# A change to a kernel

A Trainium2 kernel in Tile. Each change is traced through the code before it is run; then its result is given, and at the end why.

## The inputs

From the reference program:

~~~python
D_MODEL = 1024
BATCH = 1
SEQ = 1024
DEPTH = 1
DEC_BATCH = 8
DEC_SEQ = 4
PAST_LEN = 512
PAGE_SIZE = 128
A_HEADS = 8
A_HEAD_DIM = 64
A_WIDTH = A_HEADS * A_HEAD_DIM
Q_BLOCK = 128
B_HEADS = 4
B_HEAD_DIM = 128
B_WIDTH = B_HEADS * B_HEAD_DIM
CONV_W = 4
MLSTM_CHUNK = 64
D_FF = 4 * D_MODEL
N_MOD = 6
RMS_EPS = 1e-6
NEG_INF = -1e30
kernel_name = 'fox_mlstm_hybrid_step'
_drawn_inputs = setup_inputs
def setup_inputs(seed: int = 0) -> dict:
    key = jax.random.key(seed)
    ks = jax.random.split(key, 32)
    f32 = jnp.float32
    n_pages = PAST_LEN // PAGE_SIZE
    n_used = DEC_BATCH * n_pages
    n_phys = n_used + n_used // 4
    n_in = _n_in()
    def nrm(k, shape, s):
        return jax.random.normal(k, shape, f32) * s
    page_table = jax.random.permutation(ks[0], n_phys)[:n_used].reshape(DEC_BATCH, n_pages).astype(jnp.int32)
    return {
        'x_prompt': nrm(ks[1], (BATCH, SEQ, D_MODEL), 1.0),
        'x_sample': nrm(ks[2], (DEC_BATCH, DEC_SEQ, D_MODEL), 1.0),
        'cache_k': nrm(ks[3], (DEPTH, n_phys, PAGE_SIZE, A_HEADS, A_HEAD_DIM), 1.0),
        'cache_v': nrm(ks[4], (DEPTH, n_phys, PAGE_SIZE, A_HEADS, A_HEAD_DIM), 1.0),
        'cache_logf': jax.nn.log_sigmoid(2.0 + nrm(ks[5], (DEPTH, n_phys, PAGE_SIZE, A_HEADS), 1.0)),
        'page_table': page_table,
        'state_C': nrm(ks[6], (DEPTH, DEC_BATCH, B_HEADS, B_HEAD_DIM, B_HEAD_DIM), 0.3),
        'state_n': nrm(ks[7], (DEPTH, DEC_BATCH, B_HEADS, B_HEAD_DIM), 0.3),
        'state_m': nrm(ks[8], (DEPTH, DEC_BATCH, B_HEADS), 1.0),
        'state_conv': nrm(ks[9], (DEPTH, DEC_BATCH, CONV_W - 1, 2 * B_WIDTH), 1.0),
        'c_prompt': nrm(ks[10], (BATCH, D_MODEL), 1.0),
        'c_sample': nrm(ks[11], (DEC_BATCH, D_MODEL), 1.0),
        'w_ada': nrm(ks[12], (DEPTH, D_MODEL, N_MOD * D_MODEL), 0.5 * D_MODEL ** -0.5),
        'b_ada': nrm(ks[13], (DEPTH, N_MOD * D_MODEL), 0.02),
        'g_pre_mix': 1.0 + nrm(ks[14], (DEPTH, D_MODEL), 0.02),
        'g_post_mix': 1.0 + nrm(ks[15], (DEPTH, D_MODEL), 0.02),
        'g_pre_mlp': 1.0 + nrm(ks[16], (DEPTH, D_MODEL), 0.02),
        'g_post_mlp': 1.0 + nrm(ks[17], (DEPTH, D_MODEL), 0.02),
        'w_in': nrm(ks[18], (DEPTH, D_MODEL, n_in), D_MODEL ** -0.5),
        'b_fox_f': 2.0 + nrm(ks[19], (DEPTH, A_HEADS), 0.5),
        'b_ml_i': nrm(ks[20], (DEPTH, B_HEADS), 0.1),
        'b_ml_f': jnp.linspace(3.0, 6.0, B_HEADS, dtype=f32)[None, :] + nrm(ks[21], (DEPTH, B_HEADS), 0.1),
        'conv_w': nrm(ks[22], (DEPTH, CONV_W, 2 * B_WIDTH), CONV_W ** -0.5),
        'conv_b': nrm(ks[23], (DEPTH, 2 * B_WIDTH), 0.02),
        'w_proj_a': nrm(ks[24], (DEPTH, A_WIDTH, D_MODEL), A_WIDTH ** -0.5),
        'w_proj_b': nrm(ks[25], (DEPTH, B_WIDTH, D_MODEL), B_WIDTH ** -0.5),
        'w_out': nrm(ks[26], (DEPTH, D_MODEL, D_MODEL), D_MODEL ** -0.5),
        'w_up': nrm(ks[27], (DEPTH, D_MODEL, D_FF), D_MODEL ** -0.5),
        'w_down': nrm(ks[28], (DEPTH, D_FF, D_MODEL), D_FF ** -0.5),
    }
def setup_inputs(seed=0):
    import zlib
    import numpy as np
    out = dict(_drawn_inputs(seed))
    spreads = {}
    factors = {'cache_logf': 2.725, 'g_post_mix': 22.652, 'g_pre_mlp': 96.44, 'g_post_mlp': 114.016}
    for name, (base, spread) in spreads.items():
        noise = np.random.default_rng([zlib.crc32(name.encode()), seed]).standard_normal(out[name].shape)
        drawn = base * np.exp(spread * noise) if base else spread * noise
        out[name] = __import__('jax').numpy.asarray(drawn.astype(out[name].dtype))
    for name, factor in factors.items():
        out[name] = (out[name] * factor).astype(out[name].dtype)
    return out
~~~

## The kernel

This version passes the check below. Parts that the changes do not touch are left out, as marked.

~~~python
# ... lines 1 to 3 stand in the diff
from concourse import mybir
from concourse.masks import make_identity
from concourse._compat import with_exitstack
F32 = mybir.dt.float32
F32R = mybir.dt.float32r
BF16 = mybir.dt.bfloat16
I32 = mybir.dt.int32
U32 = mybir.dt.uint32
AF = mybir.ActivationFunctionType
ALU = mybir.AluOpType
PSUM = bass.MemoryType.PSUM
DRAM = bass.MemoryType.DRAM
P = 128
D = 1024
NP = 1024
NB = 8
TD = 4
ND = NB * TD
T = NP + ND
CH = ((0, 352), (352, 704), (704, 1056))
TQ = 264
# ... lines 25 to 33 stand in the diff
X_AT = (0, 1, 1, 1, 0, 0, 0, 6)
GW = 7
EV = ((1, 3),) * 3
CMF = (0,)
RP = (1, 3, 5, 7)
HAT = {5: (0,)}
HO = ((0, 0), (1, 0), (0, 1), (1, 1), (0, 2), (1, 2))
AW = 2
AH, AD = 8, 64
BH, BD = 4, 128
PAST = 512
PAGES = 4
KEYS = PAST + ND
FF = 4096
# ... lines 48 to 58 left out
def _mark(nc, label):
    pass
@with_exitstack
def hybrid_kernel(ctx: ExitStack, tc: tile.TileContext, ins, outs):
    nc = tc.nc
    pe, act, dve, pool, sp = nc.tensor, nc.scalar, nc.vector, nc.gpsimd, nc.sync
    uid = [0]
    def tl(pl, shape, dt=F32, tag=None, bufs=None):
        uid[0] += 1
        tag = tag or f"u{uid[0]}"
        kw = {} if bufs is None else {"bufs": bufs}
        return pl.tile(list(shape), dt, name=f"{tag}_{uid[0]}", tag=tag, **kw)
    @contextmanager
    def prio(name):
        off = PRI.get(name, 0)
        tc.cur_priority += off
        yield
# ... lines 76 to 79 left out
    def f(ap):
        return ap.bitcast(F32)
    def bc(ap, n):
        return ap.broadcast_to(list(ap.shape[:-1]) + [n])
    def tok_tiles(a, b):
        return [(t0, min(t0 + P, b)) for t0 in range(a, b, P)]
    def dram_rows(pr, sm_, t0, t1):
        m = min(max(t0, NP), t1)
        out = [(0, m - t0, pr[t0:m])] if t0 < NP else []
        if t1 > NP:
            out.append((m - t0, t1 - t0, sm_[m - NP:t1 - NP]))
        return out
    x_p = ins["x_prompt"].rearrange("a s d -> (a s) d")
    x_s = ins["x_sample"].rearrange("b t d -> (b t) d")
    ck = ins["cache_k"].rearrange("l n (q i) h d -> (l n q) (i h d)", i=2)
    cv = ins["cache_v"].rearrange("l n (q i) h d -> (l n q) (i h d)", i=2)
    clf = ins["cache_logf"].rearrange("l n (q i) h -> (l n q) (i h)", i=4)
    w_ada = ins["w_ada"].rearrange("l k c -> (l k) c")
    w_in = ins["w_in"].rearrange("l k c -> (l k) c")
    w_pa = ins["w_proj_a"].rearrange("l k c -> (l k) c")
    w_pb = ins["w_proj_b"].rearrange("l k c -> (l k) c")
    w_out = ins["w_out"].rearrange("l k c -> (l k) c")
    w_up = ins["w_up"].rearrange("l k c -> (l k) c")
    w_dn = ins["w_down"].rearrange("l k c -> (l k) c")
# ... lines 104 to 119 left out
    cst = ctx.enter_context(tc.tile_pool(name="cst", bufs=1))
    dr = ctx.enter_context(tc.tile_pool(name="dr", bufs=1, space=DRAM))
    ps = ctx.enter_context(tc.tile_pool(name="ps", bufs=1, space=PSUM))
    work = ExitStack()
    wp = work.enter_context(tc.tile_pool(name="wp", bufs=2))
    fp_ = work.enter_context(tc.tile_pool(name="fp", bufs=1))
    hps = ExitStack()
    hp = hps.enter_context(tc.tile_pool(name="hp", bufs=1, side="right"))
    big = work.enter_context(tc.tile_pool(name="big", bufs=1))
    def slot(role, shape, dt=F32):
        uid[0] += 1
        n, w = {"Pt": (3, KEYS * 2), "PT": (2, T)}.get(role, (1, T))
        t = big.tile([P, w], dt, name=f"{role}_{uid[0]}", tag=role, bufs=n)
# ... lines 133 to 138 left out
        elif len(shape) == 4:
# ... lines 140 to 142 left out
    def bank(tag):
        return tl(ps, [P, 512], F32, "ps_" + tag, PSB[tag])
    _mark(nc, "ada1")
    c9 = slot("KL", [9, D])
    sp.dma_start(c9[0:1], ins["c_prompt"])
    sp.dma_start(c9[1:9], ins["c_sample"])
    ttl = [t for a, b in CH for t in tok_tiles(a, b)]
    def load_x(i):
        xt = slot(("QA", "QB", "KA", "KB", "VA", "VB", "vT", "Pt", "Pt")[i], [P, D])
        for r0, r1, src in dram_rows(x_p, x_s, *ttl[i]):
            sp.dma_start(xt[r0:r1], src)
# ... lines 154 to 156 left out
    def load_ada(i):
        s_, q, kh = ada_piece(i)
        c0 = s_ * D + q * 512
        src = w_ada[kh * 512:(kh + 1) * 512, c0:c0 + 512].rearrange("(k p) c -> p k c", p=P)
        if i < 6:
            wr = f(tl(hp, [P, 8, 352], F32R, "Xh" if i < 3 else "Xl", 3)).rearrange("p a b -> p (a b)")[:, 0:2048].rearrange("p (k c) -> p k c", c=512)
            sp.dma_start(wr, src)
            return [wr[:, k] for k in range(4)]
        wr = []
        for h_ in range(2):
            t = f(tl(wp, [P, 2, 512], F32R, "wh" if i == 6 else "wl", NW))
            sp.dma_start(t, src[:, 2 * h_:2 * h_ + 2])
            wr += [t[:, 0], t[:, 1]]
        return wr
# ... lines 171 to 203 left out
    g_c = {n: prm[:, 48 + 8 * i:56 + 8 * i] for i, n in enumerate(("pre_mix", "post_mix", "pre_mlp", "post_mlp"))}
# ... lines 205 to 218 left out
    def split_w(shape, src, fil=False):
        nb = NW
        wr = tl(wp, shape, F32, "wr", nb)
        sp.dma_start(wr, src)
        wh = tl(wp, shape, F32R, "wh", nb)
        wl = tl(wp, shape, F32R, "wl", nb)
        lo_turn[0] += 1
        act.copy(wh, wr)
        (dve if lo_turn[0] % 2 else pool).tensor_sub(wl, wr, f(wh))
        return wh, wl
    def ada_finish(s, k0, n, msb, mod, pt):
# ... lines 230 to 232 left out
        dve.tensor_tensor(mod[:, k0:k0 + n], ptv, bc(b_ada_c[:, s * 8 + k0:s * 8 + k0 + n].unsqueeze(2), 9), ALU.add)
# ... lines 234 to 236 left out
    def gain(mod, g, plus):
        dve.scalar_tensor_tensor(mod, mod, plus, bc(g.unsqueeze(2), 9), ALU.add, ALU.mult)
    def ada_first(i):
        s_, q, kh = ada_piece(i)
        wr = ada_w[i]
        if kh == 0:
            ada_acc[0] = bank("g")
        acc = ada_acc[0]
        for k in range(4):
            pe.matmul(acc[32 * k:32 * k + 32], cs[:, 4 * kh + k], wr[k], start=kh == 0, stop=kh == 1)
        if kh == 1:
            msb = slot("Pt", [P, 512])
            act.copy(msb, acc)
            ada_finish(s_, 4 * q, 4, msb, mods[s_], bank("t")[:, 0:36])
            if s_ == 1:
# ... lines 252 to 254 left out
    def norm_x(i):
        n = ttl[i][1] - ttl[i][0]
        xt = x_l[i]
        sq = slot("stg", [P, D])
        ss = tl(cst, [P, 1], F32, "xss", 3)
        act.activation(sq[:n], xt[:n], AF.Square, accum_out=ss[:n])
        vv = tl(cst, [P, 1], F32, "xvv", 3)
        dve.tensor_scalar(vv[:n], ss[:n], 1.0 / D, EPS, ALU.mult, ALU.add)
# ... lines 263 to 265 left out
        xts.append(xt)
    H = []
    h_done = []
    def h_part(ci, q):
# ... lines 270 to 272 left out
        if len(H) == ci:
            H.append((tl(hp, [P, 8, 352], F32R, "Xh", 3), tl(hp, [P, 8, 352], F32R, "Xl", 3)))
        hh, hl = H[ci]
        for k in range(4 * q, 4 * q + 4):
# ... lines 277 to 279 left out
            for xt, (t0, t1) in zip(xts, ttl):
# ... lines 281 to 287 left out
            if m < n:
                h4 = h1[:, m:n].rearrange("p (b t) -> p b t", t=TD)
                dve.tensor_tensor(h4, pt[:, m:n].rearrange("p (b t) -> p b t", t=TD), bc(a_m[:, k, 1:9].unsqueeze(2), TD), ALU.mult)
                dve.tensor_tensor(h4, h4, bc(sh_m[:, k, 1:9].unsqueeze(2), TD), ALU.add)
            if k % 2:
                k2 = slice(k - 1, k + 1)
                act.copy(hh[:, k2], hf)
                dve.tensor_sub(hl[:, k2], hf, f(hh[:, k2]))
    def load_params():
        prow = slot("stg", [120, P])
        act.dma_start(prow[0:48], ins["b_ada"].rearrange("l (r p) -> (l r) p", p=P))
        for i, nm in enumerate(("g_pre_mix", "g_post_mix", "g_pre_mlp", "g_post_mlp")):
            act.dma_start(prow[48 + 8 * i:56 + 8 * i], ins[nm].rearrange("l (r p) -> (l r) p", p=P))
        act.dma_start(prow[80:112], ins["conv_w"].rearrange("l j (r p) -> (l j r) p", p=P))
        act.dma_start(prow[112:120], ins["conv_b"].rearrange("l (r p) -> (l r) p", p=P))
# ... lines 303 to 305 left out
    def load_gate_w():
        dve.memset(bias, 0.0)
        act.dma_start(bias[0:8], ins["b_fox_f"].rearrange("l h -> h l"))
        act.dma_start(bias[32:36], ins["b_ml_f"].rearrange("l h -> h l"))
        act.dma_start(bias[64:68], ins["b_ml_i"].rearrange("l h -> h l"))
        wr = tl(wp, [P, 8, 72], F32, "wr", NW)
# ... lines 312 to 314 left out
        wh = tl(wp, [P, 8, 72], F32R, "wh", NW)
        wl = tl(wp, [P, 8, 72], F32R, "wl", NW)
# ... lines 317 to 326 left out
        for _ in range(X_AT[i]):
# ... lines 328 to 341 left out
    def gemm(w, nk, rh, rl, evac, M=P, chunks=CH, bk="g", hook=None):
        wh, wl = w
        for a, b in chunks:
            acc = bank(bk)
            o = acc[:M, :b - a]
            for k in range(nk):
                pe.matmul(o, wh[:, k], rh(k, a, b), start=(k == 0), stop=False)
                pe.matmul(o, wh[:, k], rl(k, a, b), start=False, stop=False)
                last = pe.matmul(o, wl[:, k], rh(k, a, b), start=False, stop=(k == nk - 1))
# ... lines 351 to 387 left out
    def ada_quarter(s, q, q2, acc):
        c0 = s * D + q * 512 + q2 * 256
        for kh in range(2):
            wr = tl(wp, [P, 4, 256], F32, "wr", NW)
# ... lines 392 to 413 left out
    if True:
        LF = slot("Pt", [72, T])
        gemm(gate_w, 8, h_h, h_l, lambda a, b, o: act.activation(LF[:, a:b], o, AF.Identity, bias=bias), M=72)
        R = 36
        e = slot("Pt", [R, T])
        u = slot("Pt", [R, T])
        L = slot("nF", [R, T])
# ... lines 421 to 425 left out
        act.activation(e, L, AF.Exp, scale=-1.0)
# ... lines 427 to 432 left out
        on = bc(one[:R, 0:1], NP)
# ... lines 434 to 462 left out
    def dprep():
# ... lines 464 to 478 left out
        A = slot("PT", [P, T])
# ... lines 480 to 484 left out
        B = slot("PT", [P, T])
# ... lines 486 to 561 left out
    for fp in range(4):
# ... lines 563 to 565 left out
        if True:
            for hd in range(2):
                Q, K, V = heads[hd]
# ... lines 569 to 572 left out
                for j in range(4):
                    prob = []
                    for i in (2 * j, 2 * j + 1):
                        nk = (i + 1) * P
                        pieces = [(0, nk)] if nk <= 512 else [(0, nk // 2), (nk // 2, nk)]
# ... lines 578 to 580 left out
                        for pi, (k0, k1) in enumerate(pieces):
                            sb = bank("s")
                            s_ = sb[:, :k1 - k0]
# ... lines 584 to 601 left out
                    for m in range(j + 1):
                        pt = bank("t")
                        if m < j:
                            w_ = 512
                            blocks = ((0, 0, 0), (1, 0, P), (0, 1, 256), (1, 1, 384))
                        else:
                            w_ = 384
                            blocks = ((0, 0, 0), (1, 0, P), (1, 1, 256))
# ... lines 610 to 618 left out
                        c2 = slice(256, w_)
# ... lines 620 to 629 left out
    if True:
        HK = KEYS // 2
        def dec_scores(g):
# ... lines 633 to 635 left out
            for b2 in range(2):
                tok = (2 * g + b2) * TD
                for r in range(2):
                    h_ = slice(r * 64, (r + 1) * 64)
                    dst = QBv[h_, b2 * 60:b2 * 60 + 68].rearrange("p (a x) y -> p a x y", x=17)[:, :, b2 * 8:b2 * 8 + 9:8, r * 4:r * 4 + 4]
# ... lines 641 to 643 left out
            first = True
            for b2 in range(2):
# ... lines 646 to 650 left out
                for ft in range(4):
# ... lines 652 to 660 left out
                    for s_, k0 in ((sA, 0), (sB, HK)):
# ... lines 662 to 666 left out
                        last = pe.matmul(s_[:, :HK], lhs, KTl[:, k0:k0 + HK], start=False, stop=(b2 == 1 and ft == 3))
                    first = False
            return sA, sB, last.ins
        def dec_softmax(g, sA, sB, last):
# ... lines 671 to 687 left out
            for k0, k1, n in ((0, 4, P), (4, 5, ND)):
                src = pt[:n, k0 * 64:k1 * 64].rearrange("p (a b c) -> p a b c", b=2, c=32)
# ... lines 690 to 693 left out
        def dec_values(g, b2, PD):
# ... lines 695 to 718 left out
            for r in range(2):
                src = pt[r * 64:(r + 1) * 64, r * 4:r * 4 + 160].rearrange("p (a c) -> p a c", c=40)[:, :, 0:TD]
# ... lines 721 to 739 left out
        m1.extend(slot(r, [P, T]) for r in ("QB", "KA", "KB", "nF", "vT", "stg", "Pt", "Pt"))
# ... lines 741 to 751 left out
        for ft in range(8):
# ... lines 753 to 760 left out
    if True:
# ... lines 762 to 784 left out
        def mg(h):
            _mark(nc, f"mg{h}")
# ... lines 787 to 798 left out
        def mrec(h, qT, kT, vT):
            _mark(nc, f"mrec{h}")
            so = slot(("VA", "VB", "KL", "QA")[h], [P, T])
            sp.dma_start(so, d_sg[16 + h])
            hb_.append(so)
            Rb = slot("Pt", [P, 8, P])
            sp.dma_start(Rb.rearrange("p a b -> p (a b)"), d_r[h:h + 1, :].broadcast_to([P, NP]))
# ... lines 806 to 808 left out
            dve.tensor_tensor(ws.unsqueeze(2), g_c_, Rb[:, :, P - 1:P], ALU.add)
            act.activation(ws, ws, AF.Exp)
            dc = tl(mp, [P, 8], F32, "dc", 2)
            dve.tensor_sub(dc[:, 1:8].unsqueeze(2), Rb[:, 1:8, P - 1:P], Rb[:, 0:7, P - 1:P])
            act.activation(dc[:, 1:8], dc[:, 1:8], AF.Exp)
            E = slot("Pt", [P, 8, P])
            dve.tensor_tensor(E, Rb, bc(g_c_, P), ALU.add)
            dve.tensor_tensor(E, E, mask_k.unsqueeze(1).broadcast_to([P, 8, P]), ALU.add)
# ... lines 817 to 820 left out
            for q in range(2):
# ... lines 822 to 826 left out
                dve.tensor_tensor(Kw[:, q * 4:q * 4 + 4], ptv, bc(ws[:, q * 4:q * 4 + 4].unsqueeze(2), P), ALU.mult)
# ... lines 828 to 841 left out
            dve.tensor_tensor(qs, Rb[:, 1:8], bc(Rb[:, 0:7, P - 1:P], P), ALU.subtract)
# ... lines 843 to 845 left out
            for c in range(8):
# ... lines 847 to 855 left out
                ht = tl(mp, [P, P], F32, "ht", 2)
                dve.tensor_scalar(ht, po[:, 0:P], de[:, 1:2], None, ALU.mult)
                pt = bank("t")
                pe.transpose(pt[:, :P], ht, ident)
# ... lines 860 to 868 left out
                yield c
# ... lines 870 to 872 left out
        def mdec():
# ... lines 874 to 878 left out
            sm_v = ins["state_m"].rearrange("l b h -> (l b) h")
# ... lines 880 to 882 left out
            sp.dma_start(nrow[:, 0], ins["state_n"].rearrange("l b h d -> (l b h) d"))
            cvs = slot("stg", [NB * 3, D])
            sp.dma_start(cvs, ins["state_conv"].rearrange("l b j c -> (l b j) c"))
# ... lines 886 to 901 left out
            dve.tensor_copy(pk[:, 5], bc(pk[:, 3, TD - 1:TD], TD))
            d_pk = tl(dr, [6, ND, TD], F32, "d_pk")
# ... lines 904 to 908 left out
            sp.dma_start(pkb, d_pk[2:6].rearrange("k (h b) t -> k h (b t)", h=BH).unsqueeze(0).broadcast_to([P, 4, BH, ND]))
# ... lines 910 to 912 left out
            yield
# ... lines 914 to 920 left out
            yield
# ... lines 922 to 924 left out
            col8 = lambda c0: prm[:, c0:c0 + 8].unsqueeze(2).unsqueeze(3).broadcast_to([P, 8, NB, TD])
# ... lines 926 to 933 left out
            yield
            cvo = slot("stg", [27, D])
# ... lines 936 to 946 left out
            yield
        mdv = {}
        def mdec_heads():
            pkb, gw, wsb, nT, decay = (mdv[k] for k in ("pkb", "gw", "wsb", "nT", "decay"))
            for h in range(BH):
                qd, kd, vd = (qkd[:, k, h] for k in range(3))
                Cd = tl(hp, [P, 8, 352], F32, "Xl", 3).rearrange("p a b -> p (a b)")[:, 0:D].rearrange("p (b e) -> p b e", b=NB)
                sp.dma_start(Cd, ins["state_C"].rearrange("l b h d e -> (l b) h d e")[:, h].rearrange("b d e -> d b e"))
# ... lines 955 to 964 left out
                yield
# ... lines 966 to 971 left out
                dve.tensor_tensor(qn.rearrange("p (b t) -> p b t", t=TD), qsd.rearrange("p (b t) -> p b t", t=TD), bc(nT[:, :, h:h + 1], TD), ALU.mult)
                po = bank("o")
                pe.matmul(po[:, 0:ND], Vd[:, 0:P], Ed, start=True, stop=False)
                for b in range(NB):
                    if b % 2 == 0:
                        yield
                    pe.matmul(po[:, b * TD:(b + 1) * TD], Cd[:, b], qsd[:, b * TD:(b + 1) * TD], start=False, stop=(b == NB - 1))
                yield
# ... lines 980 to 988 left out
                pool.tensor_tensor(Kd, kv[:, 0:P].unsqueeze(1).broadcast_to([ND, NB, P]), bc(wsb[:, h].unsqueeze(2), P), ALU.mult)
                for b0 in (0, 3, 6):
                    nb = min(3, NB - b0)
                    yield
# ... lines 993 to 1006 left out
        qkv_h = [P_("mg0", mg, 0), P_("mg1", mg, 1)]
        n_st = 0
        for h in range(BH):
            if h == MD[0]:
                dec_steps = mdec()
            for c in mrec(h, *qkv_h[h]):
                if h >= MD[0] and c % MD[1] == 0 and n_st < 4:
                    _mark(nc, "mdec")
                    P_("md0", next, dec_steps)
                    n_st += 1
                    _mark(nc, f"mrec{h}")
            if h < 2:
                qkv_h.append(P_("mg", mg, h + 2))
            fill(f"m{h}")
        def dec_on(ins):
            turn[0] += 1
            if turn[0] % DH == 0 and turn[0] > DH0:
                _mark(nc, "mdec")
                with prio("mdec"), tc.issue_after(ins):
                    next(dec_steps, None)
                _mark(nc, "merge")
        turn = [0]
        dec_steps = mdec_heads()
        P_("me", merge_1, dec_on)
        _mark(nc, "mdec")
        for _ in dec_steps:
            pass
        mdec_end()
        for h in range(BH):
            pool.tensor_tensor(hb_[h][:, NP:T], hb_[h][:, NP:T], hbd[:, h], ALU.mult)
        pt = bank("t")
        pe.transpose(pt[:BH, 0:P], npr, ident)
        np_r = tl(mp, [ND, 2, BD], F32, "io", 1)
        dve.tensor_copy(np_r[:BH, 0], pt[:BH, 0:P])
# ... lines 1041 to 1048 stand in the diff
    yh = []
    for k in range(4):
# ... lines 1051 to 1057 stand in the diff
            sgs[a] = tl(yp, [P, TQ], F32, "sg", 6)
            sp.dma_start(sgs[a], d_sg[8 + ft, :, a:b])
        def evac(a, b, o):
            sg = sgs[a]
            dve.tensor_tensor(sg, o, sg, ALU.mult)
            pool.tensor_tensor(sg, m1[ft][:, a:b], sg, ALU.add)
            mh, ml = MG[a // TQ]
            act.copy(mh[:, ft], sg)
            dve.tensor_sub(ml[:, ft], sg, f(mh[:, ft]))
        return evac
    for ft in range(8):
        ev = merge_b(ft)
        if ft % 2 == 0:
            w2 = wcol(w_pb, ft * P, 4, n=2 * P)
        gemm(half(w2, ft % 2), 4, lambda k, a, b: yh[k][:, a:b], lambda k, a, b: yl[:, k, a:b], ev, chunks=CQ)
    yps.close()
    work.close()
    gt_m, sh_f, a_f, gt_f = (mods[i] for i in (2, 3, 4, 5))
    gain(gt_m, g_c["post_mix"], 0.0)
    gain(a_f, g_c["pre_mlp"], 1.0)
    gain(gt_f, g_c["post_mlp"], 0.0)
    w2p = ctx.enter_context(tc.tile_pool(name="w2p", bufs=1, reuse_waits="tile"))
    turn = [0]
    def raw_w(w, k0, nk, c0, n):
# ... lines 1082 to 1093 stand in the diff
    qp = qps.enter_context(tc.tile_pool(name="qp", bufs=1, reuse_waits="tile"))
# ... lines 1095 to 1101 stand in the diff
        t = tl(pl, [P, 640], F32, "ssq", 2)
        pool.memset(t[:, n:w_], 0.0)
        return t
    def rstd(ssq, n):
        nt = (n + P - 1) // P
        pm = bank("o")
        rv = tl(cst, [P, 5], F32, "rv", 2)
        rt = tl(cst, [P, 5], F32, "rt", 2)
        for i in range(nt):
            pe.matmul(pm[:, i:i + 1], ssq[:, i * P:(i + 1) * P], one[:, 0:1], start=True, stop=True)
        dve.tensor_scalar(rv[:, :nt], pm[:, 0:nt], 1.0 / D, EPS, ALU.mult, ALU.add)
        pool.tensor_tensor(rt[:, :nt], rv[:, :nt], bc(mhalf, nt), ALU.pow)
        return rt
    def rstd_bc(pl, rt, n):
        r = tl(pl, [P, TH], F32, "n", 8 if pl is npl else 1)[:, :n]
        for c0 in range(0, n, 512):
            c1 = min(c0 + 512, n)
            pr = bank("s")
            for t0 in range(c0, c1, P):
                w_ = min(P, n - t0)
                pe.matmul(pr[:, t0 - c0:t0 - c0 + w_], bc(rt[:w_, t0 // P:t0 // P + 1], P), ident[:w_, :w_], start=True, stop=True)
            act.copy(r[:, c0:c1], pr[:, :c1 - c0])
        return r
    def per_seq(dst, src, v, ft, m, n, op):
        v4 = lambda t_: t_[:, m:n].rearrange("p (b t) -> p b t", t=TD)
        dve.tensor_tensor(v4(dst), v4(src), bc(v[:, ft, 1:9].unsqueeze(2), TD), op)
    def scaled(y, r, gg, ft, m, n):
        dve.scalar_tensor_tensor(y[:, :m], y[:, :m], gg[:, ft, 0:1], r[:, :m], ALU.mult, ALU.mult)
        if m < n:
            dve.tensor_tensor(y[:, m:n], y[:, m:n], r[:, m:n], ALU.mult)
            per_seq(y, y, gg, ft, m, n, ALU.mult)
    def mg_h(k, a, b):
        return MG[a // TQ][0][:, k]
    def mg_l(k, a, b):
# ... lines 1136 to 1147 stand in the diff
    ssqs = {}
    def turn_x(th):
        a, b = th * TH, (th + 1) * TH
        xT = xTs[th]
        for t0, t1 in tok_tiles(a, b):
            w_ = t1 - t0
            for q in range(2):
                xt = tl(w2p, [P, 512], F32, "S", 4)
                for r0, r1, src in dram_rows(x_p, x_s, t0, t1):
                    sp.dma_start(xt[r0:r1], src[:, q * 512:(q + 1) * 512])
                pt = bank("t").rearrange("p (a b) -> p a b", b=P)
                for k in range(4):
# ... lines 1160 to 1165 stand in the diff
        xT = xTs[th]
        rt = rstd(ssqs[th], TH)
        yield
        r = rstd_bc(npl, rt, TH)
# ... lines 1170 to 1176 stand in the diff
            else:
                sq = tl(npl, [P, TH], F32, "n", 8)
                act.activation(sq, y, AF.Square)
# ... lines 1180 to 1210 stand in the diff
                        pe.matmul(o, wh[:, kk], mg_l(k, a_, b_), start=False, stop=False)
                        last = pe.matmul(o, wl[:, kk], mg_h(k, a_, b_), start=False, stop=(k == 7))
                    c = slice(a_ - a, b_ - a)
                    y = Y(th, ft)[:, c]
                    dve.tensor_copy(y, o)
                    if ft == 0:
                        act.activation(ssq[:, c], y, AF.Square)
                    else:
                        sq = tl(npl, [P, TQ], F32, "v", 4)
# ... lines 1220 to 1285 stand in the diff
        dve.tensor_tensor(S[0], a21, a22, ALU.add)
# ... lines 1287 to 1375 stand in the diff
                    act.copy(accs[a // 352](ft), o)
                else:
# ... lines 1378 to 1384 stand in the diff
                else:
                    d_h = tl(xw, [P, FC, P], F32R, f"dh{4 * q + c}", 1)
                    d_l = tl(xw, [P, FC, P], F32R, f"dl{4 * q + c}", 1)
# ... lines 1388 to 1395 stand in the diff
    def residual(a, b):
# ... lines 1397 to 1403 stand in the diff
                    pe.transpose(pt[:t1 - t0, k * P:(k + 1) * P], x1(q * 4 + k)[:, t0 - a:t1 - a], ident)
                act.copy(yt[:t1 - t0, q * 512:(q + 1) * 512], pt[:t1 - t0])
            yts.append(yt)
        return yts
    def down_last(a, b):
        n = b - a
        m = min(b, NP) - a
        acc = accs[a // 352]
        ssq = sums(xw, n)
        for ft in range(8):
            def evac(a_, b_, o):
                dve.tensor_tensor(acc(ft), acc(ft), o, ALU.add)
                sq = tl(xw, [P, 352], F32, "sq2", 2) if ft else ssq[:, :352]
                act.activation(sq, acc(ft), AF.Square)
                if ft:
                    (dve if ft == 7 else pool).tensor_tensor(ssq[:, :352], ssq[:, :352], sq, ALU.add)
                dve.tensor_scalar(acc(ft)[:, :m], acc(ft)[:, :m], gt_f[:, ft, 0:1], None, ALU.mult)
                if b > NP:
                    per_seq(acc(ft), acc(ft), gt_f, ft, m, n, ALU.mult)
            gemm(wd[ft], FC, u_h, u_l, evac, chunks=((a, b),))
        return ssq
    def finish(a, b, yts, ssq):
        acc = accs[a // 352]
        rt = rstd(ssq, b - a)
        for i, (t0, t1) in enumerate(tok_tiles(a, b)):
            w_ = t1 - t0
            yt = yts[i]
            for q in range(2):
                pt = bank("g" if b == T and i else "t")
                for k in range(4):
                    pe.transpose(pt[:w_, k * P:(k + 1) * P], acc(q * 4 + k)[:, t0 - a:t1 - a], ident)
                yq = yt[:w_, q * 512:(q + 1) * 512]
                dve.scalar_tensor_tensor(yq, pt[:w_], rt[:w_, i:i + 1], yq, ALU.mult, ALU.add)
            for r0, r1, dst in dram_rows(y_p, y_s, t0, t1):
                sp.dma_start(dst, yt[r0:r1])
    def finish_cm(a, b, ssq):
        n = b - a
        acc = accs[a // 352]
        x1 = load_x1(a, b)
        r = rstd_bc(xw, rstd(ssq, n), n)
        for ft in range(8):
            dve.tensor_tensor(acc(ft), acc(ft), r, ALU.mult)
# ... lines 1446 to 1452 stand in the diff
                    pe.transpose(pt[:w_, k * P:(k + 1) * P], acc(q * 4 + k)[:, t0 - a:t1 - a], ident)
                act.copy(yt[:w_, q * 512:(q + 1) * 512], pt[:w_])
            for r0, r1, dst in dram_rows(y_p, y_s, t0, t1):
                sp.dma_start(dst, yt[r0:r1])
    yts = None if 0 in CMF else residual(*CH[0])
    for c, (a, b) in enumerate(CH):
        ssq = down_last(a, b)
        y_ = yts
        if c < 2 and c + 1 not in CMF:
            yts = residual(*CH[c + 1])
        if c in CMF:
# ... lines 1464 to 1466 left out
_INS = [
    "x_prompt", "x_sample", "cache_k", "cache_v", "cache_logf", "page_table", "state_C", "state_n", "state_m",
    "state_conv", "c_prompt", "c_sample", "w_ada", "b_ada", "g_pre_mix", "g_post_mix", "g_pre_mlp", "g_post_mlp",
    "w_in", "b_fox_f", "b_ml_i", "b_ml_f", "conv_w", "conv_b", "w_proj_a", "w_proj_b", "w_out", "w_up", "w_down",
# ... lines 1471 to 1477 left out
def kernel(**inputs):
    import numpy as np
    import concourse.bacc as bacc
    from concourse.bass_utils import run_bass_kernel_spmd
    nc = bacc.Bacc("TRN2", target_bir_lowering=False, num_devices=1)
    arrays, ins = {}, {}
    for name in _INS:
        a = np.ascontiguousarray(inputs[name])
        arrays[f"in_{name}"] = a
        ins[name] = nc.dram_tensor(f"in_{name}", a.shape, mybir.dt.from_np(a.dtype), kind="ExternalInput").ap()
    outs = [nc.dram_tensor(f"out_{i}", s, F32, kind="ExternalOutput").ap() for i, s in enumerate(_OUTS)]
    with tile.TileContext(nc, **TCARGS) as tc:
        hybrid_kernel(tc, ins, outs)
    r = run_bass_kernel_spmd(nc, [arrays], core_ids=[0])
    return tuple(r.results[0][f"out_{i}"] for i in range(len(_OUTS)))
~~~

## The check

Each version is built for the chip and then run in the instruction-level simulator with its race detector on. The run must end, and the outputs must be finite and agree with the reference within bounds. A version can fail by a data race, a semaphore race, a deadlock, NaN or inf, wrong values, a read of memory that it has not written, or a refusal by the build. The simulator fills memory that was never written with NaN and refuses most reads of bytes that still belong to an earlier tile. Tile gives a tile its slot at its first write; tiles of one tag take their slots in the order in which the code first writes them, while other ready work may be reordered; a deadlock over slots is found when the kernel is built. The race detector takes semaphore waits and drains, with what follows from them, as order. Queue order serves between TensorE's matmuls and transposes, except in the row-tile case below; on another engine it does not order a compute instruction's write after an earlier compute instruction's read, whatever the distance. It also counts as data races, when nothing orders them, two engines on one PSUM bank and 32-partition quadrant, reads included; two matmuls from different row tiles of one tiling mode into one bank and quadrant; and two Pool instructions in which different Q7 cores both read or both write the same 16 partitions, the cores being counted from each operand's start partition. A wait on an engine's compute instruction covers its earlier compute instructions. Most reads of SBUF or PSUM bytes last written under another tensor's name are refused, padding included.

## Change 1, to the kernel above

~~~diff
--- before.py
+++ after.py
@@ -1,3 +1,4 @@
+import itertools
 from contextlib import ExitStack, contextmanager, nullcontext
 import concourse.bass as bass
 import concourse.tile as tile
@@ -25,9 +26,9 @@
 CQ = tuple((a, a + TQ) for a in range(0, T, TQ))
 PRE = 6
 TH = T // 2
-NORM_AT = ((0, 0), (0, 1), (2, 1), (3, 1), (4, 0), (4, 1))
+AT_OUT = (1, 1, 2, 1, 2, 1, 1, 0, 1, 2, 2, 2, 2, 1, 1, 1)
 XT_AT = (3, 4, 5, 6, 7)
-NORM2_AT = (0, 1, 4, 5, 6, 7)
+AT_UP = ((3, 1), (2, 2), *((0, n) for n in (1, 1, 2, 1, 2, 1, 0, 1, 1, 2, 1, 2, 2, 1, 1, 1, 1, 1, 0, 0, 0, 0)))
 NPC = 6
 NW = 3
 TCARGS = {"schedule_with_timeline_sim": True}
@@ -1041,8 +1042,7 @@
         sp.dma_start(nn_p, np_r[:BH, 0])
     mss.close()
     hps.close()
-    ms2 = ExitStack()
-    mgp = ms2.enter_context(tc.tile_pool(name="mg", bufs=1, reuse_waits="tile", side="right"))
+    mgp = ctx.enter_context(tc.tile_pool(name="mg", bufs=1, reuse_waits="tile", side="right"))
     yps = ExitStack()
     yp = yps.enter_context(tc.tile_pool(name="yp", bufs=1, side="right"))
     yl = tl(op, [P, 4, T], F32R, "oT", 1)
@@ -1051,7 +1051,7 @@
         yh.append(slot(("PT", "PT", "Pt", "raw")[k], [P, T], F32R))
         act.copy(yh[k], hb_[k])
         dve.tensor_sub(yl[:, k], hb_[k], f(yh[k]))
-    MG = [(tl(mgp, [P, 8, TQ], F32R, "X", 8), tl(mgp, [P, 8, TQ], F32R, "X", 8)) for _ in CQ]
+    MG = [tuple(tl(mgp, [P, 8, TQ], F32R, f"R{2 * q + i}", 1) for i in range(2)) for q in range(4)]
     def merge_b(ft):
         sgs = {}
         for a, b in CQ:
@@ -1082,12 +1082,12 @@
         wr = tl(w2p, [P, nk, n], F32, "raw", 2)
         sp.dma_start(wr, w[k0 * P:(k0 + nk) * P, c0:c0 + n].rearrange("(k p) c -> p k c", p=P))
         return wr
-    def split4(src):
+    def split4(src, every=3):
         h_ = tl(w2p, [P, 4, P], F32R, "ph", NPC)
         l_ = tl(w2p, [P, 4, P], F32R, "pl", NPC)
         act.copy(h_, src)
         turn[0] += 1
-        (dve if turn[0] % 3 == 0 else pool).tensor_sub(l_, src, f(h_))
+        (dve if turn[0] % every == 0 else pool).tensor_sub(l_, src, f(h_))
         return h_, l_
     _mark(nc, "wout")
     qps = ExitStack()
@@ -1095,7 +1095,6 @@
     nps = ExitStack()
     npl = nps.enter_context(tc.tile_pool(name="np", bufs=1, reuse_waits="tile"))
     d_x1 = tl(dr, [P, 8, T], F32, "d_x1")
-    d_s = tl(dr, [PRE, P, TH], F32, "d_s")
     d_u = tl(dr, [FF // P, P, T], F32, "d_u")
     def sums(pl, n):
         w_ = (n + P - 1) // P * P
@@ -1136,12 +1135,13 @@
         return MG[a // TQ][1][:, k]
     Q = []
     hi, lo = {}, {}
-    def xs(pl, dt=F32R):
-        return tl(pl, [P, 4, TH], dt, "X", 8 if pl is mgp else 7)
-    def part(name, x, hpl, lpl):
-        hi[name], lo[name] = xs(hpl), xs(lpl)
-        act.copy(hi[name], x)
-        dve.tensor_sub(lo[name], x, f(hi[name]))
+    def xs(at, dt=F32R):
+        return tl(mgp if at[0] == "R" else qp, [P, 4, TH] if dt == F32 else [P, 2, 4, TQ], dt, at, 1)
+    def part(th, name, x, at):
+        t = xs(at)
+        hi[th, name], lo[th, name] = t[:, 0], t[:, 1]
+        act.copy(t[:, 0], x)
+        dve.tensor_sub(t[:, 1], x, f(t[:, 0]))
     def after(ins):
         return tc.issue_after(ins) if ins is not None else nullcontext()
     Y = lambda th, ft: Q[th][ft // 4][:, ft % 4]
@@ -1160,6 +1160,15 @@
                     pe.transpose(pt[:, k, :w_], xt[:w_, k * P:(k + 1) * P], ident[:w_, :w_])
                 act.copy(xT[q][:, :, t0 - a:t1 - a], pt[:, :, :w_])
             yield
+    def per_seq4(dst, src, v, q, m, op):
+        v4 = lambda t_: t_[:, :, m:TH].rearrange("p f (b t) -> p f b t", t=TD)
+        dve.tensor_tensor(v4(dst), v4(src), bc(v[:, 4 * q:4 * q + 4, 1:9].unsqueeze(3), TD), op)
+    def scaled_p(y, r, gg, ft, m):
+        dve.scalar_tensor_tensor(y[:, :m], y[:, :m], gg[:, ft, 0:1], r[:, :m], ALU.mult, ALU.mult)
+    def scaled_s(Yq, r, gg, q, m):
+        r4 = r[:, m:TH].unsqueeze(1).broadcast_to([P, 4, TH - m])
+        dve.tensor_tensor(Yq[:, :, m:TH], Yq[:, :, m:TH], r4, ALU.mult)
+        per_seq4(Yq, Yq, gg, q, m, ALU.mult)
     def norms(th):
         a, b = th * TH, (th + 1) * TH
         m = min(b, NP) - a
@@ -1170,7 +1179,9 @@
         ssq2 = sums(npl, TH)
         for ft in range(8):
             y = Y(th, ft)
-            scaled(y, r, gt_m, ft, m, TH)
+            if ft % 4 == 0 and m < TH:
+                scaled_s(Q[th][ft // 4], r, gt_m, ft // 4, m)
+            scaled_p(y, r, gt_m, ft, m)
             (pool if ft % 2 else dve).tensor_tensor(y, y, xT[ft // 4][:, ft % 4], ALU.add)
             if ft == 0:
                 act.activation(ssq2[:, :TH], y, AF.Square)
@@ -1180,31 +1191,74 @@
                 (dve if ft % 2 else pool).tensor_tensor(ssq2[:, :TH], ssq2[:, :TH], sq, ALU.add)
             if ft % 4 == 3:
                 sp.dma_start(d_x1[:, ft - 3:ft + 1, a:b], Q[th][ft // 4])
-        yield
+            yield
         rt = rstd(ssq2, TH)
         yield
         r2 = rstd_bc(npl, rt, TH)
         for ft in range(8):
             y = Y(th, ft)
-            scaled(y, r2, a_f, ft, m, TH)
+            if ft % 4 == 0 and m < TH:
+                scaled_s(Q[th][ft // 4], r2, a_f, ft // 4, m)
+            scaled_p(y, r2, a_f, ft, m)
             act.activation(y[:, :m], y[:, :m], AF.Identity, bias=sh_f[:, ft, 0:1])
-            if m < TH:
-                per_seq(y, y, sh_f, ft, m, TH, ALU.add)
-            if th == 0 and ft % 4 == 3:
-                part(ft // 4, Q[0][ft // 4], qp, mgp)
+            if ft % 4 == 3 and m < TH:
+                per_seq4(Q[th][ft // 4], Q[th][ft // 4], sh_f, ft // 4, m, ALU.add)
+            yield
+    def blocks(th):
+        return [Q[th][k][:, :, c * TQ:(c + 1) * TQ] for k in range(2) for c in range(2)]
+    def operands(th):
+        B11, B12, B21, B22 = blocks(th)
+        at = AT[th]
+        part(th, "B11", B11, at["B11"])
+        part(th, "B21", B21, at["B21"])
         yield
+        if th == 0:
+            part(th, "B12", B12, at["B12"])
+            part(th, "B22", B22, at["B22"])
+            yield
+        t3 = tl(qp if at["t3"][0] == "L" else mgp, [P, 2, 4, TQ], F32, at["t3"], 1)[:, 0]
+        pool.tensor_tensor(t3, B22, B12, ALU.subtract)
+        dve.tensor_tensor(B12, B12, B11, ALU.subtract)
+        dve.tensor_tensor(B11, B22, B12, ALU.subtract)
+        dve.tensor_tensor(B21, B21, B11, ALU.subtract)
+        yield
+        part(th, "T2", B11, at["T2"])
+        part(th, "T1", B12, at["T1"])
+        yield
+        part(th, "T3", t3, at["T3"])
+        part(th, "T4", B21, at["T4"])
+        if th == 1:
+            yield
+            part(th, "B22", B22, at["B22"])
+        yield
+    AT = ({"x": ("L2", "L3"), "y": ("L0", "L1"), "t3": "L2", "B11": "R0", "B21": "R1", "B12": "L6", "B22": "R3",
+           "T1": "R2", "T2": "L3", "T3": "L0", "T4": "L2"},
+          {"x": ("R4", "R5"), "y": ("L4", "L5"), "t3": "R4", "B11": "R6", "B21": "R7", "T2": "L1", "T1": "R5",
+           "T3": "L4", "T4": "R4", "B22": "L6"})
     xTs, turns = {}, {}
     chain = iter(())
+    def steps(n):
+        for _ in range(n):
+            next(chain, None)
+    def x_tile(th):
+        if th not in turns:
+            xTs[th] = [xs(at, F32) for at in AT[th]["x"]]
+            turns[th] = turn_x(th)
+        next(turns[th], None)
+    bank_n = [0]
+    def bank8(which="gggsstto"):
+        bank_n[0] += 1
+        return bank(which[bank_n[0] % len(which)])
     for th in range(2):
         a = th * TH
-        Q.append([xs(qp, F32) for _ in range(2)])
+        Q.append([xs(at, F32) for at in AT[th]["y"]])
         ssq = ssqs[th] = sums(npl, TH)
         for fp in range(4):
             wr = raw_w(w_out, 0, 8, fp * 2 * P, 2 * P)
             for ft in (2 * fp, 2 * fp + 1):
                 pieces = [split4(wr[:, 4 * kh:4 * kh + 4, (ft % 2) * P:(ft % 2 + 1) * P]) for kh in range(2)]
                 for si, (a_, b_) in enumerate(CQ[2 * th:2 * th + 2]):
-                    o = bank("g")[:, :TQ]
+                    o = bank8("ggtgt")[:, :TQ]
                     for k in range(8):
                         (wh, wl), kk = pieces[k // 4], k % 4
                         pe.matmul(o, wh[:, kk], mg_h(k, a_, b_), start=(k == 0), stop=False)
@@ -1220,66 +1274,54 @@
                         act.activation(sq, y, AF.Square)
                         pool.tensor_tensor(ssq[:, c], ssq[:, c], sq, ALU.add)
                     with after(last.ins):
-                        if (ft, si) in NORM_AT:
-                            next(chain, None)
-                        if si and ft in XT_AT:
-                            if th not in turns:
-                                xTs[th] = [xs(mgp if th else qp, F32) for _ in range(2)]
-                                turns[th] = turn_x(th)
-                            next(turns[th], None)
-        for _ in chain:
-            pass
-        for _ in turns[th]:
-            pass
-        chain = norms(th)
+                        if th:
+                            steps(AT_OUT[2 * ft + si])
+                        elif si and ft in XT_AT:
+                            x_tile(0)
+        if th == 0:
+            for _ in turns[0]:
+                pass
+            chain = itertools.chain(norms(0), operands(0))
     _mark(nc, "up")
-    def operands():
-        (B11, B21), (B12, B22) = Q
-        t3 = xs(qp, F32)
-        pool.tensor_tensor(t3, B22, B12, ALU.subtract)
-        dve.tensor_tensor(B12, B12, B11, ALU.subtract)
-        dve.tensor_tensor(B11, B22, B12, ALU.subtract)
-        dve.tensor_tensor(B21, B21, B11, ALU.subtract)
-        part("T2", B11, mgp, mgp)
-        part("T1", B12, mgp, mgp)
-        part("T4", B21, mgp, mgp)
-        part("T3", t3, qp, qp)
-        part("B22", B22, qp, qp)
-    bank_n = [0]
-    def bank8(which="gggsstto"):
-        bank_n[0] += 1
-        return bank(which[bank_n[0] % len(which)])
-    SUB = ((0, TQ), (TQ, TH))
     def product(accs_, w, x, first):
         wh, wl = w
-        for (s0, s1), acc in zip(SUB, accs_):
+        for h, acc in accs_.items():
             o = acc[:, :TQ]
+            xh, xl = hi[h, x], lo[h, x]
             for k in range(4):
-                pe.matmul(o, wh[:, k], hi[x][:, k, s0:s1], start=first and k == 0, stop=False, skip_group_check=True)
-                pe.matmul(o, wh[:, k], lo[x][:, k, s0:s1], start=False, stop=False, skip_group_check=True)
-                last = pe.matmul(o, wl[:, k], hi[x][:, k, s0:s1], start=False, stop=k == 3, skip_group_check=True)
-        return last.ins
-    def u_out(c, ft, th):
-        act.activation(c, c, AF.Relu)
-        act.activation(c, c, AF.Square)
-        sp.dma_start(d_u[ft, :, th * TH:(th + 1) * TH], c)
-    def first_two(i, n_):
-        wr = raw_w(w_up, 0, 8, 2 * i * P, P)
-        A11, A12 = split4(wr[:, 0:4]), split4(wr[:, 4:8])
-        ab, bb = [bank8("gggtt") for _ in SUB], [bank8("gggtt") for _ in SUB]
-        s = tl(npl, [P, TH], F32, "n", 8)
-        c11 = tl(npl, [P, TH], F32, "n", 8)
-        last = product(ab, A11, 0, True)
-        step(last, 2 * n_)
-        for (s0, s1), acc in zip(SUB, ab):
-            act.copy(s[:, s0:s1], acc[:, :TQ])
-        last = product(bb, A12, 1, True)
-        step(last, 2 * n_ + 1)
-        for (s0, s1), acc in zip(SUB, bb):
-            dve.tensor_tensor(c11[:, s0:s1], acc[:, :TQ], s[:, s0:s1], ALU.add)
-        u_out(c11, 2 * i, 0)
-        sp.dma_start(d_s[n_], s)
-    def pair(i, pre):
+                pe.matmul(o, wh[:, k], xh[:, k], start=first and k == 0, stop=False, skip_group_check=True)
+                pe.matmul(o, wh[:, k], xl[:, k], start=False, stop=False, skip_group_check=True)
+                pe.matmul(o, wl[:, k], xh[:, k], start=False, stop=k == 3, skip_group_check=True)
+    quad = lambda: tl(npl, [P, TH], F32, "n", 8)
+    def u_out(c, ft, h, eng):
+        if eng == "A":
+            act.activation(c, c, AF.Relu)
+            act.activation(c, c, AF.Square)
+        else:
+            dve.scalar_tensor_tensor(c, c, 0.0, c, ALU.max, ALU.mult)
+        sp.dma_start(d_u[ft, :, h * TH:(h + 1) * TH], c)
+    def plain(i, anchors):
+        wr = raw_w(w_up, 0, 8, 2 * i * P, 2 * P)
+        for s_ in range(2):
+            c = quad()
+            pieces = [split4(wr[:, 4 * kh:4 * kh + 4, s_ * P:(s_ + 1) * P], every=99) for kh in range(2)]
+            for n_ in range(2):
+                o = bank8("ggtgt")[:, :TQ]
+                for k in range(8):
+                    (wh, wl), x, kk = pieces[k // 4], (0, f"B{k // 4 + 1}{n_ + 1}"), k % 4
+                    pe.matmul(o, wh[:, kk], hi[x][:, kk], start=(k == 0), stop=False)
+                    pe.matmul(o, wh[:, kk], lo[x][:, kk], start=False, stop=False)
+                    last = pe.matmul(o, wl[:, kk], hi[x][:, kk], start=False, stop=(k == 7))
+                act.activation(c[:, n_ * TQ:(n_ + 1) * TQ], o, AF.Relu)
+                if n_:
+                    act.activation(c, c, AF.Square)
+                    sp.dma_start(d_u[2 * i + s_, :, :TH], c)
+                with after(last.ins):
+                    at = next(anchors)
+                    for _ in range(at[0]):
+                        x_tile(1)
+                    steps(at[1])
+    def pair(i, hs):
         wr = raw_w(w_up, 0, 8, 2 * i * P, 2 * P)
         a11, a12, a21, a22 = wr[:, 0:4, 0:P], wr[:, 4:8, 0:P], wr[:, 0:4, P:], wr[:, 4:8, P:]
         S = [tl(w2p, [P, 4, P], F32, "S", 4) for _ in range(4)]
@@ -1287,89 +1329,72 @@
         dve.tensor_tensor(S[1], S[0], a11, ALU.subtract)
         dve.tensor_tensor(S[2], a11, a21, ALU.subtract)
         dve.tensor_tensor(S[3], a12, S[1], ALU.subtract)
-        ab = [bank8() for _ in SUB]
+        banks = lambda: {h: bank8() for h in hs}
         tiles = {}
-        if pre:
-            s = tl(npl, [P, TH], F32, "n", 8)
-            sp.dma_start(s, d_s[i])
-        def read(what):
-            for n_, ((s0, s1), acc) in enumerate(zip(SUB, ab)):
-                t = tl(npl, [P, TQ], F32, "v", 4)
-                tiles[what, n_] = t
-                if pre:
-                    dve.tensor_tensor(t, acc[:, :TQ], s[:, s0:s1], ALU.add)
-                else:
-                    act.copy(t, acc[:, :TQ])
-        def add(c, what, bb):
-            for n_, ((s0, s1), acc) in enumerate(zip(SUB, bb)):
-                dve.tensor_tensor(c[:, s0:s1], acc[:, :TQ], tiles[what, n_], ALU.add)
-        quad = lambda: tl(npl, [P, TH], F32, "n", 8)
-        if not pre:
-            product(ab, split4(a11), 0, True)
-            read("M1")
-            bb = [bank8() for _ in SUB]
-            product(bb, split4(a12), 1, True)
-            c11 = quad()
-            add(c11, "M1", bb)
-            u_out(c11, 2 * i, 0)
-        product(ab, split4(S[1]), "T2", pre)
-        read("U2")
-        db = [bank8() for _ in SUB]
+        c1, c2 = {h: quad() for h in hs}, {h: quad() for h in hs}
+        one_, two_ = slice(0, TQ), slice(TQ, TH)
+        def read(what, accs_):
+            for h in hs:
+                t = tiles[what, h] = tl(npl, [P, TQ], F32, "v", 4)
+                act.copy(t, accs_[h][:, :TQ])
+        def add(c, cols, what, accs_):
+            for h in hs:
+                dve.tensor_tensor(c[h][:, cols], accs_[h][:, :TQ], tiles[what, h], ALU.add)
+        ab = banks()
+        product(ab, split4(a11), "B11", True)
+        read("M1", ab)
+        bb = banks()
+        product(bb, split4(a12), "B21", True)
+        add(c1, one_, "M1", bb)
+        product(ab, split4(S[1]), "T2", False)
+        read("U2", ab)
+        db = banks()
         product(db, split4(S[0]), "T1", True)
         product(ab, split4(S[2]), "T3", False)
-        read("U3")
-        c22 = quad()
-        add(c22, "U3", db)
-        u_out(c22, 2 * i + 1, 1)
+        read("U3", ab)
+        add(c2, two_, "U3", db)
         product(ab, split4(a22), "T4", False)
-        c21 = quad()
-        for (s0, s1), acc in zip(SUB, ab):
-            if pre:
-                dve.tensor_tensor(c21[:, s0:s1], acc[:, :TQ], s[:, s0:s1], ALU.add)
-            else:
-                act.copy(c21[:, s0:s1], acc[:, :TQ])
-        u_out(c21, 2 * i + 1, 0)
+        for h in hs:
+            act.copy(c2[h][:, one_], ab[h][:, :TQ])
+            u_out(c2[h], 2 * i + 1, h, "D")
         product(db, split4(S[3]), "B22", False)
-        c12 = quad()
-        add(c12, "U2", db)
-        u_out(c12, 2 * i, 1)
-    def step(last, at):
-        if at in NORM2_AT:
-            with after(last):
-                next(chain, None)
+        add(c1, two_, "U2", db)
+        for h in hs:
+            u_out(c1[h], 2 * i, h, "A")
+    chain = itertools.chain(chain, norms(1), operands(1))
+    anchors = iter(AT_UP)
     for i in range(PRE):
-        first_two(i, i)
+        plain(i, anchors)
     for _ in chain:
         pass
-    operands()
-    for i in range(FF // (2 * P)):
-        pair(i, i < PRE)
-    nps.close()
-    qps.close()
-    ms2.close()
-    _mark(nc, "down")
+    for i in range(PRE, FF // (2 * P)):
+        pair(i, (0, 1))
     FC = 4
     NJ = FF // (FC * P)
-    dnp = ctx.enter_context(tc.tile_pool(name="dnp", bufs=1, reuse_waits="tile"))
-    xw = ctx.enter_context(tc.tile_pool(name="xw", bufs=1, reuse_waits="tile", side="right"))
-    def trio(tag):
-        t = [tl(dnp, [P, T], F32, tag, 8).rearrange("p (a b) -> p a b", b=352) for _ in range(3)]
-        return lambda ft: t[ft // 3][:, ft % 3]
-    def load_u(j):
+    JS = [*range((PRE + 1) // 2, NJ), *range((PRE + 1) // 2)]
+    def load_u(n_):
         out = []
         for i in range(FC):
-            lt = tl(dnp, [P, T], F32R, "ul", 8)
-            ht = tl(dnp, [P, T], F32R, "uh", 8)
-            sp.dma_start(f(lt), d_u[j * FC + i])
+            t = tl(mgp, [P, 2, T], F32R, f"R{4 * (n_ % 2) + i}", 1)
+            ht, lt = t[:, 0], t[:, 1]
+            sp.dma_start(f(lt), d_u[JS[n_] * FC + i])
             act.copy(ht, f(lt))
             (dve if i % 2 else pool).tensor_sub(lt, f(lt), f(ht))
             out.append((ht, lt))
         return (lambda k, a, b: out[k][0][:, a:b]), (lambda k, a, b: out[k][1][:, a:b])
+    for i in range(PRE):
+        pair(i, (1,))
+        if i == 1:
+            u_0 = load_u(0)
+    nps.close()
+    qps.close()
+    _mark(nc, "down")
+    xw = ctx.enter_context(tc.tile_pool(name="xw", bufs=1, reuse_waits="tile"))
     acc_t = [tl(xw, [P, 8, 352], F32, f"acc{c}", 1) for c in range(3)]
     accs = [lambda ft, c=c: acc_t[c][:, ft] for c in range(3)]
     wd = []
     for j in range(NJ):
-        u_h, u_l = load_u(j)
+        u_h, u_l = load_u(j) if j else u_0
         def down_evac(ft):
             def evac(a, b, o):
                 if j == 0:
@@ -1378,7 +1403,7 @@
                     dve.tensor_tensor(accs[a // 352](ft), accs[a // 352](ft), o, ALU.add)
             return evac
         for q in range(2):
-            wr = raw_w(w_dn, j * FC, FC, q * 512, 512)
+            wr = raw_w(w_dn, JS[j] * FC, FC, q * 512, 512)
             for c in range(4):
                 if j < NJ - 1:
                     gemm(split4(wr[:, :, c * P:(c + 1) * P]), FC, u_h, u_l, down_evac(4 * q + c))
@@ -1388,8 +1413,15 @@
                     act.copy(d_h, wr[:, :, c * P:(c + 1) * P])
                     dve.tensor_sub(d_l, wr[:, :, c * P:(c + 1) * P], f(d_h))
                     wd.append((d_h, d_l))
+    free, at_ = [], [0]
+    def half_slot():
+        if not free:
+            t = tl(mgp, [P, 2, T], F32, f"R{at_[0] % 4}", 1)
+            at_[0] += 1
+            free.extend((t[:, 0], t[:, 1]))
+        return free.pop(0)
     def load_x1(a, b):
-        t = [tl(dnp, [P, T], F32, "uh", 8).rearrange("p (a b) -> p a b", b=352) for _ in range(3)]
+        t = [half_slot().rearrange("p (a b) -> p a b", b=352) for _ in range(3)]
         for i, n_ in enumerate((3, 3, 2)):
             sp.dma_start(t[i][:, 0:n_], d_x1[:, 3 * i:3 * i + n_, a:b])
         return lambda ft: t[ft // 3][:, ft % 3]
@@ -1397,7 +1429,7 @@
         x1 = load_x1(a, b)
         yts = []
         for t0, t1 in tok_tiles(a, b):
-            yt = tl(dnp, [P, T], F32, "ul", 8)[:, :D]
+            yt = half_slot()[:, :D]
             for q in range(2):
                 pt = bank("s")
                 for k in range(4):
@@ -1446,7 +1478,7 @@
             (pool if ft in RP else dve).tensor_tensor(acc(ft), acc(ft), x1(ft), ALU.add)
         for t0, t1 in tok_tiles(a, b):
             w_ = t1 - t0
-            yt = tl(dnp, [P, T], F32, "ul", 8)[:, :D]
+            yt = half_slot()[:, :D]
             for q in range(2):
                 pt = bank("t")
                 for k in range(4):
~~~

### Trace

1. The diff, hunk by hunk.
- `AT_OUT` and `AT_UP` replace the `NORM_AT` tables. `mgp` moves to `ctx`, and `MG` gets tags R0..R7, one buffer each.
- `split4` gains `every`, and `d_s` goes. `xs` and `part` now take named slots L0..L6 or R0..R7.
- `norms` yields per `ft`, and the sample columns use `scaled_s` and `per_seq4`.
- `operands(th)` splits each half into quarters. `plain` and `pair(i, hs)` replace `first_two` and `pair(i, pre)`.
- `load_u` uses R tags and the order `JS`. `xw` opens on the left.
- `half_slot` packs two [P, T] halves into one tile of R0..R3 for `load_x1` and every `yt`.

2. Sizes. [P,8,264], [P,2,4,264], [P,4,528] and [P,2,1056] are all 8448 bytes per partition, so every reuse of a tag fits. `mgp` stays at 8 x 8448, `qp` at 7 x 8448. In the down phase the eight R tiles equal the former 16 x 4224 of `dnp`. Space does not grow.

3. Step counts. `norms` yields 1+8+1+8 = 18 and `operands` 5, so 23 per half. `AT_OUT` sums to 21, and B11, B21, B12, B22 of half 0 exist after step 20, before `plain` looks them up. `AT_UP` has 24 entries for 6 x 2 x 2 anchors. Its steps sum to 25 = 2+18+5, and its x steps to 5, the number of token tiles in 528..1056. `xTs[1]` exists before `norms(1)` begins. No lookup fails.

4. Slots in `operands(0)`. t3 takes L2 and T2 takes L3 after x is dead. T3 takes L0 after T1 and T2 have been copied out. T4 takes L2 after T3 has read t3. Half 1: T2 in L1 follows T4 of half 0, T1 in R5 follows x, and T3 in L4 follows the reads of `Q[1][0]`. These are in order.

5. Does B22 of half 1 in L6 meet B12 of half 0? The 25th step falls on anchor 19, while `plain(5)` still reads `hi[0,"B12"]`. The copy must wait for those matmuls. Nothing in `plain(5)` needs the new L6 tile, and `issue_after` constrains only PE instructions, of which `part` has none. The writer can be delayed without a cycle.

6. Algebra. The code forms T1 = B12-B11, T2 = B22-T1, T3 = B22-B12, T4 = B21-T2. C11 = M1+M2, U2 = M1+S2T2, U3 = U2+S3T3. C22 = U3+S1T1, C21 = U3+A22T4 and C12 = U2+S1T1+S4B22. The columns `one_` and `two_` match. Reopening `ab` with start False adds where the bits are set, as the Trainium skill's PSUM page states; each of these banks holds one group.

7. Norm operands. For half 1, m = 496, so `scaled_s` covers [P,4,32] and `per_seq4` [P,4,8,4] with a broadcast last dimension. `col8` already uses [P,8,NB,TD] on such operands. The group scaling at ft 0 and 4 precedes each add, and the shift at ft 3 and 7 follows all four scalings.

8. `JS` = 3,4,5,6,7,0,1,2. `load_u(0)` reads d_u rows 12..15, written by pairs 6 and 7. It takes R0..R3, last read by half 0 pairs, all earlier in the code. `load_u(7)` takes R4..R7, so R0..R3 are free at the tail.

9. The tail, by hand. CMF = (0,), so `yts` starts as None. At c=0, `down_last` runs, then `residual(352,704)`, then the CMF branch. The branch body is left out, but `finish_cm(a, b, ssq)` is the function for it. `residual` takes six halves: x1 gets R0a, R0b, R1a, and its three `yt` get R1b, R2a, R2b. `finish_cm(0,352)` takes six more: x1 gets R3a, R3b and a new R0a; its `yt` get the new R0b, new R1a, new R1b.

10. Can the new R1 tile be written? The tag has one buffer. The old R1 tile holds `yts[0]` of chunk 1, which `finish(352,704)` reads, rewrites and stores: `dve.scalar_tensor_tensor(yq, pt[:w_], rt[:w_, i:i + 1], yq, ...)`, then `sp.dma_start(dst, yt[r0:r1])`. That code comes after `down_last` of c=1, later than `finish_cm`. So `act.copy(yt[:w_, ...], pt[:w_])` for the second and third token tiles of `finish_cm` waits for `finish` of chunk 1.

11. Can `finish` of chunk 1 overtake it, as `plain(5)` could in step 5? Its bank is `bank("g" if b == T and i else "t")`, and b = 704 gives "t". `finish_cm` takes six "t" banks before it: #1, #2 for the first token tile, #3..#6 for the two blocked ones. Banks #3..#6 are released only by copies into the new R1 tile. The "t" tile of `finish`, after #6 in tag order, needs a free slot beyond those four, so "t" would need five buffers.

12. Is "t" that deep? `PSB` is left out, but PSUM has 8 banks for g, s, t and o, and `bank8` cycles "gggsstto". That points to 3, 2, 2, 1. With two, #3 and #4 fill "t" and #5 can never be written. The cycle is: #5 waits for #3's copy, the copy waits for R1, R1 waits for `finish`, and `finish`'s transpose waits behind #5. The former "ul" and "uh" tags had eight separate slots each, so no chunk 0 `yt` waited for a chunk 1 `yt`.

13. Weighing. Step 5's early L6 write is harmless because its blocked copy holds nothing that `plain(5)` needs. Step 10's blocked copies do hold the PSUM slots that their release depends on, whatever the schedule. No earlier fault appears in operands, bytes or values. The forecast is a slot deadlock in the tail, found when the kernel is built. What remains open is the unseen depth of "t" and the three unseen lines of the last loop.

Verdict before the run: it deadlocks (chance of passing: 14 in 100).

### Result

The version deadlocked.

~~~text
DeadlockException: Deadlock detected!
Tile R2_3175_19205 (needed by I-19207, InstDMACopy from kernel.py::1426) is waiting for a slot of tag 'R2' of pool 'mg' (bufs=1); all of that tag's slots are held by R2_3140_18961.
Tile R1_3154_19034 (needed by I-19040, InstTensorCopy from kernel.py::1486) is waiting for a slot of tag 'R1' of pool 'mg' (bufs=1); all of that tag's slots are held by R1_3137_18945.
Tile ps_t_3157_19048 (needed by I-19049, InstMatmult from kernel.py::1485) is waiting for a slot of tag 'ps_t' of pool 'ps' (bufs=2); all of that tag's slots are held by ps_t_3155_19035, ps_t_3156_19041.
Tile ps_g_3217_19486 (needed by I-19487, InstMatmult from kernel.py::1466) is waiting for a slot of tag 'ps_g' of pool 'ps' (bufs=3); all of that tag's slots are held by ps_g_3214_19467, ps_g_3215_19473, ps_g_3216_19480.
If the tiles on a line above must be live at the same time, raise bufs= for their tag or give some of them another tag.
  line 1521, in kernel: with tile.TileContext(nc, **TCARGS) as tc:
~~~

## Trying a fix

Steps 10 to 12 name it. R1_3154 is the new R1 tile of `finish_cm`, held up by R1_3137 with `yts[0]` of chunk 1; ps_t_3155 and ps_t_3156 fill "t" before ps_t_3157. R2_3175 is `load_x1` of chunk 2; ps_g_3217 belongs to the last `finish`.

~~~diff
--- before.py
+++ after.py
@@ -1414,11 +1414,12 @@
                     dve.tensor_sub(d_l, wr[:, :, c * P:(c + 1) * P], f(d_h))
                     wd.append((d_h, d_l))
-    free, at_ = [], [0]
-    def half_slot():
-        if not free:
-            t = tl(mgp, [P, 2, T], F32, f"R{at_[0] % 4}", 1)
-            at_[0] += 1
-            free.extend((t[:, 0], t[:, 1]))
-        return free.pop(0)
+    free, at_ = {0: [], 2: []}, {0: 0, 2: 0}
+    def half_slot(r0=0):
+        fr = free[r0]
+        if not fr:
+            t = tl(mgp, [P, 2, T], F32, f"R{r0 + at_[r0] % 2}", 1)
+            at_[r0] += 1
+            fr.extend((t[:, 0], t[:, 1]))
+        return fr.pop(0)
     def load_x1(a, b):
         t = [half_slot().rearrange("p (a b) -> p a b", b=352) for _ in range(3)]
@@ -1430,5 +1431,5 @@
         yts = []
         for t0, t1 in tok_tiles(a, b):
-            yt = half_slot()[:, :D]
+            yt = half_slot(2)[:, :D]
             for q in range(2):
                 pt = bank("s")
~~~

Residual rows now live in R2 and R3, everything short-lived in R0 and R1. Each reuse of R0 or R1 waits only for earlier code. The second `yt` of chunk 2 still waits in R2 for `finish` of chunk 1, but it holds only "s" banks, which that `finish` never takes, so no cycle remains. Space is unchanged. The open risk is a race or a wrong value that the build failure hid, since the changed kernel has never been simulated. Chance of passing: 80 in 100.

The patched version passed the check.

The run confirms that the build orders the whole tail and that the remaining wait of chunk 2's rows for chunk 1's `finish` closes no cycle; the patched version was not run on a chip. The patch cures the fault. It keeps the packing and gives up the single rotation over R0 to R3, so `finish_cm` reuses R0 and R1 after fewer tiles.

## Why change 1 failed

Slots of one tag are given in first-write order, by the check's text, so a later `finish` cannot take a "t" bank ahead of earlier ones that wait for its own release. Before the change, "ul" had eight slots of single rows. Chunk 0's rows could therefore be freed by their own stores and did not need a slot that chunk 1's rows held.

On a chip. The build stops while the instructions are being ordered, so no program exists and nothing reaches a chip.

The trace in hindsight. The forecast was right, by the real cause. Steps 9 to 11 decided it, by counting halves and "t" banks by hand. Recounted, 21 steps in `AT_OUT`, 25 in `AT_UP`, 23 yields per half and six halves per call hold. Step 12 took the depths "3, 2, 2, 1" from `bank8`; the message confirms 3 for "g" and 2 for "t", while "s" and "o" stay unprinted. Step 9 took the call of `finish_cm` from left-out lines, and the message's copy from it confirms the call. The patched version leaves step 5's early write to L6 as it was and passed, so that write closes no cycle.

To carry over. When a change packs several buffers into one tile, list which packed parts live longest, since the slot is free only when the last of them is done. Then check that no earlier-coded user that holds slots of another tag waits for that slot while the code that frees it needs a slot of that other tag and none can come free before.
